# A change to a kernel

A Trainium2 kernel in raw Bass. Each change is traced through the code before it is run; then its result is given, and at the end why.

## The inputs

From the reference program:

~~~python
D_MODEL = 1024
BATCH = 1
SEQ = 512
DEPTH = 1
DEC_BATCH = 1
DEC_SEQ = 256
PAST_LEN = 128
GRID_W = 64
EPS = 1e-6
POOL_WIDTH = D_MODEL // 2
POOL_WINDOWS = (2, 4, 8, 16)
POOL_GROUPS = len(POOL_WINDOWS)
POOL_GROUP_DIM = POOL_WIDTH // POOL_GROUPS
HEAD_DIM = 64
N_Q_HEADS = 8
N_KV_HEADS = 2
GQA_GROUP = N_Q_HEADS // N_KV_HEADS
ATTN_WIDTH = N_Q_HEADS * HEAD_DIM
KV_WIDTH = N_KV_HEADS * HEAD_DIM
MIX_WIDTH = POOL_WIDTH + ATTN_WIDTH
IN_WIDTH = POOL_WIDTH + ATTN_WIDTH + 2 * KV_WIDTH
ROPE_HALF = HEAD_DIM // 2
ROPE_THETA = 10000.0
ATTN_SCALE = 1.0 / math.sqrt(HEAD_DIM)
Q_BLOCK = 128
PEER_HEADS = 8
PEER_NKEYS = 128
PEER_EXPERTS = PEER_NKEYS * PEER_NKEYS
PEER_KEY_DIM = 256
PEER_HALF = PEER_KEY_DIM // 2
PEER_TOPK = 16
PEER_CHUNK = 128
kernel_name = "hymba_pool_gqa_peer_encoder"
_drawn_inputs = setup_inputs
def setup_inputs(seed: int = 0) -> dict:
    key = jax.random.key(seed)
    ks = jax.random.split(key, 15)
    f32 = jnp.float32
    nrm = lambda k, shape, s: jax.random.normal(k, shape, f32) * s
    return {
        "x_prompt": nrm(ks[0], (BATCH, SEQ, D_MODEL), 1.0),
        "x_sample": nrm(ks[1], (DEC_BATCH, DEC_SEQ, D_MODEL), 1.0),
        "norm1_g": 1.0 + nrm(ks[2], (DEPTH, D_MODEL), 0.02),
        "w_in": nrm(ks[3], (DEPTH, D_MODEL, IN_WIDTH), D_MODEL ** -0.5),
        "pool_w": nrm(ks[4], (DEPTH, POOL_GROUPS, POOL_GROUP_DIM, POOL_GROUP_DIM), POOL_GROUP_DIM ** -0.5),
        "pool_scale": 1.0 + nrm(ks[5], (DEPTH, POOL_WIDTH), 0.02),
        "q_norm_g": 1.0 + nrm(ks[6], (DEPTH, HEAD_DIM), 0.02),
        "k_norm_g": 1.0 + nrm(ks[7], (DEPTH, HEAD_DIM), 0.02),
        "w_out": nrm(ks[8], (DEPTH, MIX_WIDTH, D_MODEL), MIX_WIDTH ** -0.5),
        "norm2_g": 1.0 + nrm(ks[9], (DEPTH, D_MODEL), 0.02),
        "peer_wq": nrm(ks[10], (DEPTH, D_MODEL, PEER_HEADS * PEER_KEY_DIM), D_MODEL ** -0.5),
        "peer_subkeys": nrm(ks[11], (DEPTH, PEER_HEADS, 2, PEER_NKEYS, PEER_HALF), PEER_HALF ** -0.5),
        "peer_u": nrm(ks[12], (DEPTH, PEER_EXPERTS, D_MODEL), D_MODEL ** -0.5),
        "peer_v": nrm(ks[13], (DEPTH, PEER_EXPERTS, D_MODEL), PEER_HEADS ** -0.5),
    }
def setup_inputs(seed=0):
    import zlib
    import numpy as np
    out = dict(_drawn_inputs(seed))
    spreads = {}
    factors = {'norm1_g': 2.779, 'pool_scale': 8.216, 'q_norm_g': 8.0, 'k_norm_g': 8.0, 'norm2_g': 21.362}
    for name, (base, spread) in spreads.items():
        noise = np.random.default_rng([zlib.crc32(name.encode()), seed]).standard_normal(out[name].shape)
        drawn = base * np.exp(spread * noise) if base else spread * noise
        out[name] = __import__('jax').numpy.asarray(drawn.astype(out[name].dtype))
    for name, factor in factors.items():
        out[name] = (out[name] * factor).astype(out[name].dtype)
    return out
~~~

## The kernel

This version passes the check below. Parts that the changes do not touch are left out, as marked.

~~~python
import numpy as np
from contextlib import ExitStack
import concourse.bass as bass
from concourse import mybir
P = 128
D = 1024
KD = D // P
SEQ_TILES = ((0, 4), (4, 2))
TT = 6
TOK = TT * P
HALF = TOK // 2
WC = 256
N_WIN, N_WOUT, HEADS = 5, 4, 8
N_W = N_WIN + N_WOUT + HEADS
QK = 640
K_COL, V_COL, POOL_COL = 512, 640, 768
ZW = 1280
NK = 128
TOPK = 16
EPS = 1e-6
LOWEST = -3.4028234663852886e38
GRID_W, ROPE_HALF, ROPE_THETA = 64, 32, 10000.0
WINDOWS = (2, 4, 8, 16)
DT = 4
NDEN, NSPA = DT * P, (TT - DT) * P
BLK = 32
NBLK = NDEN // BLK
SG = 4
NG_DEN = NDEN // SG
CH = 8
RING = 6
DOTS = 2 * NK
SBUF0 = 16512
ITEMS = 2 * DOTS
PARTS = 8 * 15
def group_slab(g):
    return 8 + g * 105 // NG_DEN
def topk_slab(q):
    return q * 80 // PARTS
def dots_by(e):
    return min(5 * max(min(e - 6, 75), 0) // 3 + 11 * max(e - 81, 0) // 4, 243)
def items_by(e):
    return min(ITEMS, dots_by(NK - 1) + (ITEMS - dots_by(NK - 1)) * max(e - 1, 0) // 124)
def slab_at(i):
    return (NK - CH + i) % NK
GELU_LATE = min(e for e in range(NK) if items_by(e) >= DOTS) + 2
class Steps:
    def __init__(self, eng, sem):
        self.eng, self.sem, self.n = eng, sem, 0
    def did(self, instruction):
        instruction.then_inc(self.sem, 1)
        self.n += 1
        return self.n
    def settle(self):
        self.eng.wait_ge(self.sem, self.n)
    def step(self, instruction):
        self.did(instruction)
        self.settle()
    def rewind(self):
        self.settle()
        self.eng.sem_inc(self.sem, -self.n)
        self.n = 0
def build(nc, io):
    F32, F32R, U32 = mybir.dt.float32, mybir.dt.float32r, mybir.dt.uint32
    ALU, ACT, AX = mybir.AluOpType, mybir.ActivationFunctionType, mybir.AxisListType
    ds = bass.ds
    ctx = ExitStack()
    with ctx:
        def sb(name, words, dt=F32):
            return ctx.enter_context(nc.sbuf_tensor(name, [P, words], dt))
        def sem(name):
            return ctx.enter_context(nc.semaphore(name))
        def at(name, word, words, dt=F32):
            return nc.alloc_sbuf_tensor_at(name, [P, words], dt, offset=SBUF0 + 4 * word)
        FTh_ = at("feat_hi", 0, 6144, F32R)
        FTl_ = at("feat_lo", 6144, 6144, F32R)
        Wr_ = at("w_raw", 12288, 4096)
        Wh_ = at("w_hi", 16384, 4096, F32R)
        Wl_ = at("w_lo", 20480, 4096, F32R)
        A_ = at("arena_a", 24576, 17664)
        B_ = at("arena_b", 42240, 5760)
        KV_ = at("keys_values", 48000, 3840, F32R)
        vecs = at("vecs", 51840, 20)
        ident = at("ident", 51864, P)
        iota = at("iota", 51992, P)
        poolw = at("poolw", 52120, 4 * P)
        st = at("stats", 52632, 384)
        iu = at("index_u32", 53016, 192, U32)
        iu2 = at("topk_u32", 24576 + 9728, 512, U32)
        SP_ = at("sparse", 48000, 3840)
        eidx_ = at("expert_ids", 48000 + 2816, 256, U32)
        ring_a, ring_b, ring_c = at("ring_a", 4096, 2048), at("ring_b", 6144 + 4096, 2048), at("ring_c", 16384, 2048)
        ua_hi, ua_lo = at("ua_hi", 24576 + 13312, 1024, F32R), at("ua_lo", 24576 + 14336, 1024, F32R)
        vh_ = at("v_hi_slots", 24576 + 4096, 4096, F32R)
        vla_, vlb_ = at("v_lo_slots_a", 24576 + 8192, 2048, F32R), at("v_lo_slots_b", 24576 + 15360, 2048, F32R)
        Gb_ = at("gates_b", 0, 4096)
        yf_ = at("y_final", 6144, 4096)
        ps = ctx.enter_context(nc.psum_tensor("ps", [P, 8, 512], F32))
        def view(buf, at, *shape):
            n = int(np.prod(shape))
            v = buf[:, at:at + n]
            if len(shape) == 2:
                return v.rearrange("p (a b) -> p a b", a=shape[0])
            if len(shape) == 3:
                return v.rearrange("p (a b c) -> p a b c", a=shape[0], b=shape[1])
            if len(shape) == 4:
                return v.rearrange("p (a b c d) -> p a b c d", a=shape[0], b=shape[1], c=shape[2])
            return v
        FTh, FTl = view(FTh_, 0, KD, TOK), view(FTl_, 0, KD, TOK)
        Wr, Wh, Wl = (view(w, 0, 2, KD, WC) for w in (Wr_, Wh_, Wl_))
        g1, g2, pool_scale = vecs[:, 0:8], vecs[:, 8:16], vecs[:, 16:20]
        y = view(A_, 0, TT, D)
        z = view(A_, 6144, TT, ZW)
        qkr = view(A_, 13824, TT, QK)
        PTh, PTl = (view(w, 0, 2, 4, 2 * P) for w in (Wh_, Wl_))
        qpT = view(A_, 6144, 2, 2, TOK)
        xs = view(A_, 6144, TT, D)
        skT = view(A_, 15360, 16, P)
        xst = view(A_, 6144, KD, TOK)
        pooled = [B_[:, 0:TOK], B_[:, TOK:2 * TOK], B_[:, 0:TOK], A_[:, 1024:1024 + TOK]]
        zn = view(B_, 1536, 2, QK)
        rt = view(B_, 2816, 2, 320)
        rt_dve = view(A_, 0, 2, 320)
        gqk = B_[:, 3456:4096]
        band = view(B_, 4096, 2, 5, P)
        Pb = view(B_, 0, 4, 512)
        kTh, kTl = KV_[:, 0:TOK], KV_[:, TOK:2 * TOK]
        Vh, Vl = view(KV_, 2 * TOK, TT, 192), view(KV_, 2 * TOK + TT * 192, TT, 192)
        Vh2, Vl2 = (v.rearrange("p t (a b) -> p t a b", a=3)[:, :, 0:3:2, :] for v in (Vh, Vl))
        cos = view(B_, 5376, TT, 2, 16)
        sin = view(B_, 5568, TT, 2, 16)
        ss1, rs1, ss2, rs2, tmp6 = (st[:, 6 * i:6 * i + 6] for i in range(5))
        ss10, rs10, tmp10 = st[:, 32:92], st[:, 92:152], st[:, 152:212]
        nmax, rsum, rrec = st[:, 212:224], st[:, 224:236], st[:, 236:248]
        table_word, exp_word = st[:, 264:265], st[:, 265:266]
        ssum8, srec8 = st[:, 248:256], st[:, 256:264]
        def yt(t):
            return y[:, t, :] if t < DT else SP_[:, (t - DT) * D:(t - DT + 1) * D]
        FDh, FDl = view(FTh_, 0, KD, NDEN), view(FTl_, 0, KD, NDEN)
        FSh, FSl = view(FTh_, KD * NDEN, KD, NSPA), view(FTl_, KD * NDEN, KD, NSPA)
        xg = view(A_, 10240, 2, D)
        g2r = B_[:, 4736:5760]
# ... lines 143 to 163 left out
        CV = view(B_, 2368, HEADS, TOPK)
        IDX = view(B_, 2496, 2, P)
        CE = view(B_, 2752, HEADS, TOPK)
# ... lines 167 to 191 left out
        sq1, var1, root1, rstd1_ok = (sem(n) for n in ("sq1", "var1", "root1", "rstd1_ok"))
        z_mm, z_ev = sem("z_mm"), sem("z_ev")
        var10, root10, zn_ok, rope_ok, rope_dve, rope_step = (
            sem(n) for n in ("var10", "root10", "zn_ok", "rope_ok", "rope_dve", "rope_step"))
        pool_mm, pool_ev, mix_mm, mix_hi, mix_lo = (sem(n) for n in ("pool_mm", "pool_ev", "mix_mm", "mix_hi", "mix_lo"))
        qk_tr, k_hi, k_lo, q_hi, q_lo, v_parts = (
            sem(n) for n in ("qk_tr", "k_hi", "k_lo", "q_hi", "q_lo", "v_parts"))
        qk_mm, max_ok, exp_ok, sum_inv, p_ok, p_tr, pt_hi, pt_lo, pv_mm, o_hi, o_lo = (
            sem(n) for n in ("qk_mm", "max_ok", "exp_ok", "sum_inv", "p_ok", "p_tr", "pt_hi", "pt_lo", "pv_mm", "o_hi",
                             "o_lo"))
# ... lines 202 to 210 left out
        gel_out = [sem(f"gel_out{i}") for i in range(3)]
        s_load = [sem(f"s_load{i}") for i in range(2)]
        s_read, oh2_ok, oh1_ok, ohg_ok, g_mm, g_ev = (
            sem(n) for n in ("s_read", "oh2_ok", "oh1_ok", "ohg_ok", "g_mm", "g_ev"))
        g_out = [sem(f"g_out{i}") for i in range(2)]
        ce_ok, ce_exp, gate_ok, gts_ok, par_tr, par_ev = (
            sem(n) for n in ("ce_ok", "ce_exp", "gate_ok", "gts_ok", "par_tr", "par_ev"))
        ids_ok = [sem(f"ids_ok{i}") for i in range(2)]
        row_in = [sem(f"row_in{i}") for i in range(RING)]
        item_ok, hid_gelu = sem("item_ok"), sem("hid_gelu")
        v_in = [sem(f"v_in{i}") for i in range(4)]
        gel_in = [sem(f"gel_in{i}") for i in range(4)]
        G_in = [sem(f"G_in{i}") for i in range(2)]
        a_mul, a_hi, a_lo, v_hi, v_lo, a_mm, acc_done, acc_ev, done = (
            sem(n) for n in ("a_mul", "a_hi", "a_lo", "v_hi", "v_lo", "a_mm", "acc_done", "acc_ev", "done"))
        dve_step, zero_v = sem("dve_step"), sem("zero_v")
        y_tiles = (4, 5, 0, 1, 2, 3)
        score_tiles = (4, 5, 0, 1, 2, 3)
        spilled = {1: 0, 2: 1, 3: 2, 5: 3}
        topk_tiles = (1, 2, 5, 3)
        softmax_tiles = (0, 4, 1, 2, 5, 3)
        softmax_step = {t: topk_slab(30 * i + 29) + 1 for i, t in enumerate(topk_tiles)}
        softmax_step[0] = softmax_step[4] = -1
        flip_slab = {t: softmax_step[t] + 3 if t else 5 for t in range(DT)}
        def groups_in(e):
            return [g for g in range(NG_DEN) if group_slab(g) == e]
        def parts_in(e):
            return [q for q in range(PARTS) if topk_slab(q) == e]
        def score_unit(q):
            return q // 15 * 4 + q % 15 // 3 if q % 15 < 12 and q % 15 % 3 == 0 else None
        x_tiles = [io["x_prompt"][0, P * t:P * t + P, :] for t in range(4)] + \
# ... lines 242 to 251 left out
        def rope_views(t, scratch):
            src = zn[:, t % 2, :].rearrange("p (g a i) -> p g a i", a=2, i=16)
            dst = qkr[:, t, :].rearrange("p (g a i) -> p g a i", a=2, i=16)
            c = cos[:, t, :, :].unsqueeze(1).to_broadcast([P, 10, 2, 16])
            s = sin[:, t, :, :].unsqueeze(1).to_broadcast([P, 10, 2, 16])
            ta, tb = (scratch[:, i, :].rearrange("p (h g i) -> p h g i", g=2, i=16) for i in range(2))
            lo, hi = (src[:, :, a, :].rearrange("p (h g) i -> p h g i", g=2) for a in range(2))
            dlo, dhi = (dst[:, :, a, :].rearrange("p (h g) i -> p h g i", g=2) for a in range(2))
            return ta, tb, ((lo, c, hi, s, ALU.subtract, dlo), (lo, s, hi, c, ALU.add, dhi))
        NG = len(units) // 2
        NU = len(units)
        def pe_split_product(out, lh, ll, rh, rl, first, last):
            nc.tensor.matmul(out, lh, rh, start=first, stop=False)
            nc.tensor.matmul(out, lh, rl, start=False, stop=False)
            return nc.tensor.matmul(out, ll, rh, start=False, stop=last)
        block = ctx.enter_context(nc.Block())
        @block.sync
        def _(sp):
            def load_xt(k):
                sp.dma_start(xst[:, k, :], io["xT"][:, k, :]).then_inc(xt_in[k], 16)
            def load_w(n, slot):
                sp.dma_start(Wr[:, slot, :, :], io["w_all"][ds(n, 1), :, :, :].squeeze(0)).then_inc(w_in[slot], 16)
# ... lines 274 to 285 left out
            for dst, src in smalls:
                sp.dma_start(dst, src).then_inc(small_in, 16)
            for gi in range(2):
                sp.dma_start(band[:, gi, :, :], io["band"][gi]).then_inc(band_in[gi], 16)
# ... lines 290 to 305 left out
            def load_u(e):
                sp.dma_start(ur[e % 3], io["uT"][e]).then_inc(u_in[e % 3], 16)
            sp.wait_ge(y_ev, 6 + 24)
            load_u(0)
            def load_scores(i):
                t, h = topk_tiles[i // 8], i % 8
                sp.dma_start(s_in[:, i % 2, :, :], s_dram[h, :, spilled[t], :].rearrange("p (a b) -> p a b", a=2)
                             ).then_inc(s_load[i % 2], 16)
# ... lines 314 to 334 left out
            def load_v(e):
                sp.dma_start(vr[:, e % 4, :], io["v"][slab_at(e)]).then_inc(v_in[e % 4], 16)
            def load_gel(e):
                sp.dma_start(gel2[:, e % 4, :], gel_dram[slab_at(e)]).then_inc(gel_in[e % 4], 16)
            def load_gates(c, piece):
                b0 = 4 * piece
                sp.dma_start(G2[c % 2][:, b0:b0 + 4, :, :],
                             g_dram[slab_at(CH * c) // CH, :, b0:b0 + 4, :].rearrange("p b (e t) -> p b e t", e=CH)
                             ).then_inc(G_in[c % 2], 16)
# ... lines 344 to 394 left out
            for half in range(2):
                cols = slice(512 * half, 512 * half + 512)
                sp.wait_ge(acc_ev, 2 * DT - 1 + half)
                sp.dma_start(out_tiles[DT - 1][:, cols], yf[:, DT - 1, cols]).then_inc(done, 16)
            sp.wait_ge(done, 16 * (TT + 1))
        @block.scalar
        def _(act):
            act.sem_inc(exp_ok, 3)
            act.sem_inc(z_ev, 6)
            def w_split_hi(n):
                act.wait_ge(w_in[n % 2], 16 * (n // 2 + 1))
                if 2 <= n < 2 + N_WIN:
                    act.wait_ge(z_mm, 6 * (n - 1))
                elif n >= 2:
                    act.wait_ge(y_mm, 6 * (n - 1 - N_WIN))
                nc.scalar.activation(Wh[:, n % 2, :, :], Wr[:, n % 2, :, :], ACT.Copy).then_inc(w_hi, 1)
            act.dma_start(vecs[:, :], io["vecs"]).then_inc(vec_in, 16)
            act.dma_start(xst[:, 0, :], io["xT"][:, 0, :]).then_inc(xt_in[0], 16)
            act.wait_ge(w_half, 16)
            nc.scalar.activation(Wh[:, 0, 0:4, :], Wr[:, 0, 0:4, :], ACT.Copy).then_inc(w_half_hi, 1)
            act.wait_ge(vec_in, 16)
            for k in range(KD):
                if k == 2:
                    act.wait_ge(w_in[0], 16)
                    nc.scalar.activation(Wh[:, 0, 4:8, :], Wr[:, 0, 4:8, :], ACT.Copy).then_inc(w_hi, 1)
                act.wait_ge(xt_in[k], 16)
                nc.scalar.activation(FTh[:, k, :], xst[:, k, :], ACT.Copy, scale=g1[:, k:k + 1]).then_inc(ft_hi, 1)
            w_split_hi(1)
            act.wait_ge(warm, 1)
            for t in range(3):
# ... lines 425 to 427 left out
                nc.scalar.activation(ps[:, 6:8, :], y[:, t, :].rearrange("p (a b) -> p a b", a=2), ACT.Square,
                                     accum_out=ss1[:, t:t + 1]).then_inc(sq1, 1)
            act.wait_ge(var1, 1)
            nc.scalar.activation(rs1, tmp6, ACT.Sqrt).then_inc(root1, 1)
            act.wait_ge(rstd1_ok, 1)
            def z_out(c):
                for t in range(TT):
                    if c == 3 and t == 1:
                        act.wait_ge(var10, 1)
                        nc.scalar.activation(rs10, tmp10, ACT.Sqrt).then_inc(root10, 1)
                    act.wait_ge(z_mm, 6 * c + t + 1)
                    nc.scalar.activation(z[:, t, c * WC:(c + 1) * WC], ps[:, t, 0:WC], ACT.Copy,
                                         scale=rs1[:, t:t + 1]).then_inc(z_ev, 1)
# ... lines 441 to 443 left out
                    w_split_hi(c + 2)
            def pooled_out(gi):
                for q, (t0, n) in enumerate(SEQ_TILES):
                    act.wait_ge(pool_mm, 2 * gi + q + 1)
                    if gi >= 2:
                        act.wait_ge(mix_mm, 2 * (gi - 2) + q + 1)
                    nc.scalar.activation(pooled[gi][:, t0 * P:(t0 + n) * P], ps[:, q + (6 if gi == 3 else 0), 0:n * P],
                                         ACT.Copy).then_inc(pool_ev, 1)
            def mix_out(gi):
                for q, (t0, n) in enumerate(SEQ_TILES):
                    act.wait_ge(mix_mm, 2 * gi + q + 1)
                    nc.scalar.activation(FTh[:, 4 + gi, t0 * P:(t0 + n) * P], ps[:, q + (6 if gi == 3 else 2), 0:n * P],
                                         ACT.Copy, scale=pool_scale[:, gi:gi + 1]).then_inc(mix_hi, 1)
            def flip_out(r):
                act.wait_ge(qk_tr, r + 1)
                dst, b, ok = (kTh, 6, k_hi) if r == 0 else (FTh[:, r - 1, :], 6 - 2 * (r % 2), q_hi)
                nc.scalar.activation(dst[:, 0:512], ps[:, b, :], ACT.Copy).then_inc(ok, 1)
                nc.scalar.activation(dst[:, 512:768], ps[:, b + 1, 0:256], ACT.Copy).then_inc(ok, 1)
            nc.scalar.activation(exp_word, vecs[:, 0:1], ACT.Exp)
            act.wait_ge(zero_v, 2)
            nc.scalar.activation(Vh2, z[:, :, V_COL:V_COL + P].rearrange("p t (a b) -> p t a b", a=2),
                                 ACT.Copy).then_inc(v_parts, 1)
            pooled_out(0)
            flip_out(0)
            flip_out(1)
            pooled_out(1)
            mix_out(0)
            flip_out(2)
            pooled_out(2)
            mix_out(1)
            flip_out(3)
            mix_out(2)
            flip_out(4)
            def pt_out(j, u):
                n = SEQ_TILES[units[u][0]][1]
                if u % 2 == 0:
                    act.wait_ge(pv_mm, j * NG + (u // 2 + 1))
                act.wait_ge(p_tr, j * NU + (u + 5))
                nc.scalar.activation(PTh[:, u // 2 % 2, 0:n, (u % 2) * P:(u % 2 + 1) * P],
                                     ps[:, 3 + u % 3, 0:n * P].rearrange("p (a b) -> p a b", a=n),
                                     ACT.Copy).then_inc(pt_hi, 1)
            def o_out(j, q):
                t0, n = SEQ_TILES[q]
                act.wait_ge(pv_mm, j * NG + (last_group[q] + 3))
                nc.scalar.activation(FTh[:, ds(j, 1), t0 * P:(t0 + n) * P].squeeze(1), ps[:, 6 + q, 0:n * P],
                                     ACT.Copy).then_inc(o_hi, 1)
            def pair(j, first=False):
                for u, (q, hh, t) in enumerate(units):
# ... lines 492 to 516 left out
            def flipped(i):
                k = i % 8
                act.wait_ge(xn_tr, i + 1)
                nc.scalar.activation(FSh[:, k, :] if i < 8 else FDh[:, k, :],
                                     ps[:, 4 + i % 4, 0:NSPA if i < 8 else NDEN], ACT.Copy,
                                     scale=g2[:, k:k + 1]).then_inc(xn_hi, 1)
# ... lines 523 to 533 left out
            for t in (0, 2):
                nc.scalar.activation(xs[:, t, :], yt(t), ACT.Copy, scale=rs2[:, t:t + 1]).then_inc(xs_act, 1)
            for i in range(8, 16):
                flipped(i)
            act.dma_start(y_dram.rearrange("t p d -> p t d"), y[:, 0:DT, :]).then_inc(y_out, 16)
            w_split_hi(10)
            def q_out(h, n):
                act.wait_ge(qp_mm, 4 * h + n + 1)
                dst = qpT[:, h % 2, n % 2, :]
                nc.scalar.activation(dst[:, NDEN:TOK] if n < 2 else dst[:, 0:NDEN],
                                     ps[:, n, 0:NSPA if n < 2 else NDEN], ACT.Copy).then_inc(qp_ev, 1)
            def score_out(h, i):
                t, b = score_tiles[i], 4 + (6 * h + i) % 4
                act.wait_ge(s_mm, 6 * h + i + 1)
                if i == 1 and h >= 2:
                    act.wait_ge(s_out[h % 2], 16 * (h // 2))
                dst = s_sb[:, h % 2, spilled[t], :] if t in spilled else s_early[:, h, t // 4, :]
                nc.scalar.activation(dst, ps[:, b, 0:256], ACT.Copy,
                                     scale=rs2[:, t:t + 1] if t >= DT else 1.0).then_inc(s_ev, 1)
            def u_split_hi(e):
                act.wait_ge(u_in[e % 3], 16 * (e // 3 + 1))
                nc.scalar.activation(uh[e % 3], ur[e % 3], ACT.Copy).then_inc(u_hi, 1)
            for h in range(HEADS):
                if h >= 2:
# ... lines 558 to 572 left out
                if h + 11 < N_W:
                    act.wait_ge(w_in[(h + 11) % 2], 16 * ((h + 11) // 2 + 1))
                    act.wait_ge(qp_mm, 4 * h + 4)
                    nc.scalar.activation(Wh[:, (h + 11) % 2, :, :], Wr[:, (h + 11) % 2, :, :],
                                         ACT.Copy).then_inc(w_hi, 1)
                if h == 5:
                    u_split_hi(0)
# ... lines 580 to 595 left out
            def gates_out(g):
                b = g // 8
                act.wait_ge(g_mm, g + 1)
                if g % 8 == 0 and b >= 2:
                    act.wait_ge(g_out[b % 2], 64 * (b // 2))
                nc.scalar.activation(Gst[:, b % 2, :, (g % 8) * SG:(g % 8 + 1) * SG], G_ps[g % 2],
                                     ACT.Copy).then_inc(g_ev, 1)
            def exp_of(t):
                act.wait_ge(ce_ok, softmax_tiles.index(t) + 1)
                e = gts[:, t - DT, :, :] if t >= DT else CE
                nc.scalar.activation(e, e, ACT.Exp).then_inc(ce_exp, 1)
            def v_split_hi(e):
                act.wait_ge(v_in[e % 4], 16 * (e // 4 + 1))
                nc.scalar.activation(vh[:, e % 4, :], vr[:, e % 4, :], ACT.Copy).then_inc(v_hi, 1)
            def a_split_hi(e):
                act.wait_ge(a_mul, e + 1)
                nc.scalar.activation(Ah[:, e % 2, :], Aw[:, e % 2, :], ACT.Copy).then_inc(a_hi, 1)
            def store_g(b, piece):
                c0 = 4 * piece
                act.wait_ge(g_ev, 8 * b + 8)
                act.dma_start(g_dram[c0:c0 + 4, :, b, :].rearrange("c p x -> p c x"),
                              Gst[:, b % 2, CH * c0:CH * (c0 + 4), :].rearrange("p (c e) t -> p c (e t)", c=4)
                              ).then_inc(g_out[b % 2], 16)
# ... lines 619 to 650 left out
            def gelu_hid(chunk):
                act.wait_ge(item_ok, DOTS if chunk else 192)
                h_ = hid[:, 1, 64:P] if chunk else SP_[:, 2560:2752]
                nc.scalar.activation(h_, h_, ACT.Gelu).then_inc(hid_gelu, 1)
# ... lines 655 to 657 left out
                if 1 <= e < NK - 1:
                    a_split_hi(e + 1)
                if e + 3 < NK:
                    v_split_hi(e + 3)
                if e + 7 < NK:
                    act.wait_ge(v_lo, e + 4)
                    act.dma_start(vr[:, (e + 7) % 4, :], io["v"][slab_at(e + 7)]).then_inc(v_in[(e + 7) % 4], 16)
                if e == 4:
                    gelu_hid(0)
                if e == GELU_LATE:
                    gelu_hid(1)
        @block.gpsimd
        def _(pool):
            for v in (Vh, Vl):
                nc.gpsimd.memset(v.bitcast(F32), 0.0).then_inc(zero_v, 1)
            steps = Steps(pool, rope_step)
            for t in range(0, TT, 2):
                pool.wait_ge(zn_ok, t // 2 + 1)
                ta, tb, turns = rope_views(t, rt)
                for a, c, b, s, op, dst in turns:
                    steps.did(nc.gpsimd.tensor_tensor(ta, a, c, ALU.mult))
                    steps.step(nc.gpsimd.tensor_tensor(tb, b, s, ALU.mult))
                    ins = nc.gpsimd.tensor_tensor(dst, ta, tb, op)
                    if op == ALU.subtract:
                        steps.step(ins)
                ins.then_inc(rope_ok, 1)
                pool.wait_ge(rope_ok, t // 2 + 1)
            def scale(j):
                for u, (q, hh, t) in enumerate(units):
                    n = SEQ_TILES[q][1]
                    pool.wait_ge(sum_inv, j * NU + (u + 1))
                    nc.gpsimd.tensor_tensor(Pb[:, u % 4, 0:n * P], Pb[:, u % 4, 0:n * P],
                                            rrec[:, u:u + 1].to_broadcast([P, n * P]), ALU.mult).then_inc(p_ok, 1)
            with pool.Fori(0, 4) as j:
                scale(j)
            pool.wait_ge(rstd2_ok, 1)
            pool.wait_ge(qp_mm, 4)
            pool.wait_ge(g2_in, 16)
            for s in range(2):
                nc.gpsimd.tensor_tensor(xg[:, s, :], yt(DT + s), g2r, ALU.mult).then_inc(xg_mul, 1)
                pool.wait_ge(xg_mul, s + 1)
                nc.gpsimd.tensor_tensor(xg[:, s, :], xg[:, s, :], rs2[:, DT + s:DT + s + 1].to_broadcast([P, D]),
                                        ALU.mult).then_inc(xg_ok, 1)
            v_rows = io["v"].rearrange("a b d -> (a b) d")
            def gather(n):
                m = n % DOTS
                if n < DOTS:
                    s, j = m // P, m % P
                    if j % 64 == 0:
                        pool.wait_ge(ids_ok[s], j // 64 + 1)
                else:
                    s, j = m % 2, m // 2
                if n >= RING:
                    pool.wait_ge(item_ok, n - RING + 1)
                nc.gpsimd.indirect_dma_start(
                    out=ring[n % RING], out_offset=None, in_=io["u_rows"] if n < DOTS else v_rows,
                    in_offset=bass.IndirectOffsetOnAxis(ap=eidx[:, s, j:j + 1], axis=0)).then_inc(row_in[n % RING], 16)
            pool.wait_ge(qp_mm, 4 * HEADS)
            before_v = dots_by(NK - 1)
            for n in range(before_v + 2):
                gather(n)
            sent = before_v + 2
            for e in range(NK):
                while sent < min(ITEMS, items_by(e) + 3):
                    gather(sent)
                    sent += 1
        @block.vector
        def _(dve):
# ... lines 726 to 730 left out
            def w_split_lo(n):
                dve.wait_ge(w_hi, n + 1)
                tt(Wl[:, n % 2, :, :], Wr[:, n % 2, :, :], Wh[:, n % 2, :, :].bitcast(F32),
                   ALU.subtract).then_inc(w_lo, 1)
            def newton(r, root, a, tmp, ok):
                dve.wait_ge(root, 1)
                steps.step(nc.vector.reciprocal(r, r))
                steps.step(tt(tmp[1], r, r, ALU.mult))
                steps.step(tt(tmp[1], tmp[1], a, ALU.mult))
                steps.step(ts(tmp[1], tmp[1], -0.5, 1.5, ALU.mult, ALU.add))
                return tt(r, r, tmp[1], ALU.mult)
            dve.wait_ge(w_half_hi, 1)
            tt(Wl[:, 0, 0:4, :], Wr[:, 0, 0:4, :], Wh[:, 0, 0:4, :].bitcast(F32), ALU.subtract).then_inc(w_half_lo, 1)
            for k in range(KD):
                if k == 2:
# ... lines 746 to 749 left out
                nc.vector.scalar_tensor_tensor(FTl[:, k, :], xst[:, k, :], g1[:, k:k + 1],
                                               FTh[:, k, :].bitcast(F32), ALU.mult, ALU.subtract).then_inc(ft_lo, 1)
            w_split_lo(1)
            for t in range(3, TT):
# ... lines 754 to 759 left out
            dve.wait_ge(sq1_dve, 3)
            ts(tmp6, ss1, 1.0 / D, EPS, ALU.mult, ALU.add).then_inc(var1, 1)
            newton(rs1, root1, tmp6, (None, ss1), None).then_inc(rstd1_ok, 1)
            for n in range(2, 4):
# ... lines 764 to 793 left out
            def mix_rest(gi):
                for q, (t0, n) in enumerate(SEQ_TILES):
                    dve.wait_ge(mix_hi, 2 * gi + q + 1)
                    nc.vector.scalar_tensor_tensor(
                        FTl[:, 4 + gi, t0 * P:(t0 + n) * P], ps[:, q + (6 if gi == 3 else 2), 0:n * P],
                        pool_scale[:, gi:gi + 1],
                        FTh[:, 4 + gi, t0 * P:(t0 + n) * P].bitcast(F32), ALU.mult, ALU.subtract).then_inc(mix_lo, 1)
            def q_rest(r):
                for i, (b, c) in enumerate(((0, 512), (1, 256))):
                    dve.wait_ge(q_hi, 2 * (r - 1) + i + 1)
                    tt(FTl[:, r - 1, b * 512:b * 512 + c], ps[:, 6 - 2 * (r % 2) + b, 0:c],
                       FTh[:, r - 1, b * 512:b * 512 + c].bitcast(F32), ALU.subtract).then_inc(q_lo, 1)
            dve.wait_ge(v_parts, 1)
            tt(Vl2, z[:, :, V_COL:V_COL + P].rearrange("p t (a b) -> p t a b", a=2), Vh2.bitcast(F32),
               ALU.subtract).then_inc(v_parts, 1)
            for b, c in ((0, 512), (1, 256)):
                dve.wait_ge(k_hi, b + 1)
                tt(kTl[:, b * 512:b * 512 + c], ps[:, 6 + b, 0:c], kTh[:, b * 512:b * 512 + c].bitcast(F32),
                   ALU.subtract).then_inc(k_lo, 1)
            q_rest(1)
            mix_rest(0)
            q_rest(2)
            mix_rest(1)
            q_rest(3)
            mix_rest(2)
            q_rest(4)
            def row_max(j, u):
                n = SEQ_TILES[units[u][0]][1]
                dve.wait_ge(qk_mm, j * NU + (u + 1))
                nc.vector.tensor_reduce(nmax[:, u:u + 1], ps[:, u % 3, 0:n * P], AX.X, ALU.max,
                                        negate=True).then_inc(max_ok, 1)
            def pt_rest(j, u):
                n = SEQ_TILES[units[u][0]][1]
                g, cols = u // 2 % 2, slice((u % 2) * P, (u % 2 + 1) * P)
                dve.wait_ge(pt_hi, j * NU + (u + 1))
                tt(PTl[:, g, 0:n, cols], ps[:, 3 + u % 3, 0:n * P].rearrange("p (a b) -> p a b", a=n),
                   PTh[:, g, 0:n, cols].bitcast(F32), ALU.subtract).then_inc(pt_lo, 1)
            def o_rest(j, q):
                t0, n = SEQ_TILES[q]
                dve.wait_ge(o_hi, j * 2 + (q + 1))
                tt(FTl[:, ds(j, 1), t0 * P:(t0 + n) * P].squeeze(1), ps[:, 6 + q, 0:n * P],
                   FTh[:, ds(j, 1), t0 * P:(t0 + n) * P].squeeze(1).bitcast(F32), ALU.subtract).then_inc(o_lo, 1)
            def pair(j, first=False):
                if first:
# ... lines 838 to 862 left out
            def flipped_rest(i):
                k, n = i % 8, NSPA if i < 8 else NDEN
                hi, lo = (FSh, FSl) if i < 8 else (FDh, FDl)
                dve.wait_ge(xn_hi, i + 1)
                nc.vector.scalar_tensor_tensor(lo[:, k, :], ps[:, 4 + i % 4, 0:n], g2[:, k:k + 1],
                                               hi[:, k, :].bitcast(F32), ALU.mult, ALU.subtract).then_inc(xn_lo, 1)
            for c in range(N_WOUT):
                for i, t in enumerate(y_tiles):
                    dve.wait_ge(y_mm, 6 * c + i + 1)
                    cols = slice(c * WC, (c + 1) * WC)
                    tt(yt(t)[:, cols], yt(t)[:, cols], ps[:, t, 0:WC], ALU.add).then_inc(y_ev, 1)
                if c < 3:
                    w_split_lo(7 + c)
# ... lines 876 to 888 left out
            def topk_0(s, si):
                for p in range(2):
                    steps.did(nc.vector.max(sv[:, p, 0:8], s[:, p, :]))
                steps.settle()
                for p in range(2):
                    steps.did(nc.vector.max_index(si[:, p, 0:8], sv[:, p, 0:8], s[:, p, :]))
                    steps.did(nc.vector.match_replace(s_cut[:, p, :], sv[:, p, 0:8], s[:, p, :], LOWEST))
                steps.settle()
                for p in range(2):
                    steps.did(nc.vector.max(sv[:, p, 8:16], s_cut[:, p, :]))
            def topk_1(si, cv):
                steps.settle()
                for p in range(2):
                    steps.did(nc.vector.max_index(si[:, p, 8:16], sv[:, p, 8:16], s_cut[:, p, :]))
                steps.did(tt(comb[:, 0:128].rearrange("p (a b) -> p a b", a=TOPK),
                             sv[:, 0, :].unsqueeze(2).to_broadcast([P, TOPK, 8]),
                             sv[:, 1, 0:8].unsqueeze(1).to_broadcast([P, TOPK, 8]), ALU.add))
                steps.did(tt(comb[:, 128:136], sv[:, 1, 8:16], sv[:, 0, 0:1].to_broadcast([P, 8]), ALU.add))
                steps.settle()
                steps.did(nc.vector.max(cv[:, 0:8], comb))
            def topk_2(ci, cv):
                steps.settle()
                steps.did(nc.vector.max_index(ci[:, 0:8], cv[:, 0:8], comb))
                steps.did(nc.vector.match_replace(comb_cut, cv[:, 0:8], comb, LOWEST))
                steps.settle()
                steps.step(nc.vector.max(cv[:, 8:16], comb_cut))
                steps.did(nc.vector.max_index(ci[:, 8:16], cv[:, 8:16], comb_cut))
            def decode_0(b):
                steps.settle()
                steps.did(ts(ab_u[:, 0, :], ci_u[b], 3, 15, ALU.logical_shift_right, ALU.bitwise_and))
                steps.did(ts(ab_u[:, 1, :], ci_u[b], 7, None, ALU.bitwise_and))
                steps.did(ts(t_u, ci_u[b], 4, 8, ALU.logical_shift_right, ALU.bitwise_and))
                steps.did(nc.vector.tensor_copy(sif, si_u[b]))
                steps.settle()
                steps.step(tt(ab_u[:, 1, :], ab_u[:, 1, :], t_u, ALU.bitwise_or))
                steps.did(nc.vector.tensor_copy(jf.rearrange("p a h k -> p a (h k)"), ab_u))
            def decode(p, idx):
                steps.settle()
                steps.step(tt(eq, jf[:, p, :, :].unsqueeze(3).to_broadcast([P, 4, TOPK, TOPK]),
                              iota[:, 0:TOPK].unsqueeze(1).unsqueeze(1).to_broadcast([P, 4, TOPK, TOPK]),
                              ALU.is_equal))
                steps.step(tt(eq, eq, sif[:, :, p, :].unsqueeze(2).to_broadcast([P, 4, TOPK, TOPK]), ALU.mult))
                steps.did(nc.vector.tensor_reduce(idx.rearrange("p (h k) -> p h k", h=4), eq, AX.X, ALU.add))
            def best(t, h):
                return CV[:, h, :] if t < DT else cvs[:, t - DT, h, :]
            def keys_of(t, p, quad):
                cols = slice(64 * quad, 64 * quad + 64)
                return IDX[:, p, cols] if t < DT else idxs[:, t - DT, p, cols]
            def expert_ids(t, quad):
                s, cols = t - DT, slice(64 * quad, 64 * quad + 64)
                steps.settle()
                nc.vector.scalar_tensor_tensor(eidx[:, s, cols], idxs[:, s, 0, cols], float(NK), idxs[:, s, 1, cols],
                                               ALU.mult, ALU.add).then_inc(ids_ok[s], 1)
            def u_split_lo(e):
                dve.wait_ge(u_hi, e + 1)
                tt(ul[e % 3], ur[e % 3], uh[e % 3].bitcast(F32), ALU.subtract).then_inc(u_lo, 1)
            def topk_now(t, h):
                b = t // 4
# ... lines 947 to 974 left out
            def softmax_first(t):
                src, e = (cvs[:, t - DT, :, :], gts[:, t - DT, :, :]) if t >= DT else (CV, CE)
                if 1 <= t < DT:
                    dve.wait_ge(par_tr, t)
                tt(e, src, src[:, :, 0:1].to_broadcast([P, HEADS, TOPK]), ALU.subtract).then_inc(ce_ok, 1)
            def softmax_rest(t):
                e = gts[:, t - DT, :, :] if t >= DT else CE
                dve.wait_ge(ce_exp, softmax_tiles.index(t) + 1)
                steps.step(nc.vector.tensor_reduce(ssum8, e, AX.X, ALU.add))
                steps.step(nc.vector.reciprocal(srec8, ssum8))
                tt(e, e, srec8.unsqueeze(2).to_broadcast([P, HEADS, TOPK]), ALU.mult
                   ).then_inc(gts_ok if t >= DT else gate_ok, 1)
            def one_hots(g):
                t = g // 32
                dve.wait_ge(par_ev, t + 1)
                if g >= 4:
                    dve.wait_ge(g_mm, g - 3)
                c = (g % 32) * SG
                tt(oh_2[:, g % 4, :, :], iota[:, :].unsqueeze(1).to_broadcast([P, SG, P]),
                   par[:, t % 2, 1, c:c + SG].unsqueeze(2).to_broadcast([P, SG, P]), ALU.is_equal
                   ).then_inc(oh2_ok, 1)
            def take_params(t):
                dve.wait_ge(par_tr, t + 1)
                if t >= 2:
                    dve.wait_ge(ohg_ok, 32 * (t - 1))
                nc.vector.tensor_copy(par[:, t % 2, :, :],
                                      ps[:, 6, 0:384].rearrange("p (a b) -> p a b", a=3)).then_inc(par_ev, 1)
# ... lines 1002 to 1022 left out
            def dot(n):
                s, j = n // P, n % P
                dve.wait_ge(row_in[n % RING], 16 * (n // RING + 1))
                nc.vector.scalar_tensor_tensor(ring[n % RING], ring[n % RING], 1.0, xg[:, s, :], ALU.mult, ALU.mult,
                                               accum_out=hid[:, s, j:j + 1]).then_inc(item_ok, 1)
            def weighted_add(n):
                s, j = n % 2, (n - DOTS) // 2
                dve.wait_ge(row_in[n % RING], 16 * (n // RING + 1))
                if n >= DOTS + 2:
                    dve.wait_ge(item_ok, n - 1)
                nc.vector.scalar_tensor_tensor(yt(DT + s), ring[n % RING], hid[:, s, j:j + 1], yt(DT + s),
                                               ALU.mult, ALU.add).then_inc(item_ok, 1)
            def weights_of(chunk):
                dve.wait_ge(gts_ok, 2)
                dve.wait_ge(hid_gelu, chunk + 1)
                flat = SP_[:, 2304 + 192:2560] if chunk else SP_[:, 2304:2304 + 192]
                h_ = SP_[:, 2560 + 192:2816] if chunk else SP_[:, 2560:2560 + 192]
                steps.step(tt(h_, h_, flat, ALU.mult))
            def v_split_lo(e):
                dve.wait_ge(v_hi, e + 1)
                tt(vl[e % 4], vr[:, e % 4, :], vh[:, e % 4, :].bitcast(F32), ALU.subtract).then_inc(v_lo, 1)
            def weigh(e):
                if e < CH:
# ... lines 1046 to 1056 left out
            def a_split_lo(e):
                dve.wait_ge(a_hi, e + 1)
                tt(Al[:, e % 2, :], Aw[:, e % 2, :], Ah[:, e % 2, :].bitcast(F32), ALU.subtract).then_inc(a_lo, 1)
            softmax_first(0)
            softmax_first(4)
# ... lines 1062 to 1119 left out
            for i in range(2 * DT):
                t, cols = i // 2, slice((i % 2) * 512, (i % 2 + 1) * 512)
                dve.wait_ge(acc_done, i + 1)
                tt(yf[:, t, cols], yf[:, t, cols], ps[:, (i + 4) % 8, :], ALU.add).then_inc(acc_ev, 1)
        @block.tensor
        def _(pe):
            mm = nc.tensor.matmul
            pe.sem_inc(p_tr, 4)
            pe.sem_inc(pv_mm, 2)
            pe.wait_ge(zero_v, 2)
            for i in range(18):
                last = mm(ps[:, 7, :], KV_[:, 2 * TOK:2 * TOK + P], KV_[:, 2 * TOK:2 * TOK + 512], start=True, stop=True)
# ... lines 1132 to 1161 left out
                                for s in range(max(t - 1, 0), min(t + 2, n))]
                        for m, (s, kind) in enumerate(srcs):
                            last = mm(ps[:, q + (6 if gi == 3 else 0), t * P:(t + 1) * P],
                                      z[:, t0 + s, POOL_COL + gi * P:POOL_COL + (gi + 1) * P],
                                      band[:, gi % 2, kind, :], start=m == 0, stop=m == len(srcs) - 1)
                    last.then_inc(pool_mm, 1)
            def group_map(gi):
                for q, (t0, n) in enumerate(SEQ_TILES):
                    pe.wait_ge(pool_ev, 2 * gi + q + 1)
                    if gi:
                        pe.wait_ge(mix_lo, 2 * (gi - 1) + q + 1)
                    mm(ps[:, q + (6 if gi == 3 else 2), 0:n * P], poolw[:, gi * P:(gi + 1) * P],
                       pooled[gi][:, t0 * P:(t0 + n) * P], start=True, stop=True).then_inc(mix_mm, 1)
            def flip_qk(r):
                if r == 2:
                    pe.wait_ge(k_lo, 2)
                elif r >= 3:
                    pe.wait_ge(q_lo, 2 * (r - 2))
                col = K_COL if r == 0 else (r - 1) * P
                for t in range(TT):
                    last = nc.tensor.transpose(ps[:, 6 - 2 * (r % 2) + t // 4, (t % 4) * P:(t % 4 + 1) * P],
                                               qkr[:, t, col:col + P], ident[:, :])
                last.then_inc(qk_tr, 1)
            pe.wait_ge(small_in, 16 * len(smalls))
            pe.wait_ge(z_ev, 6 + 30)
            windows(0)
            pe.wait_ge(rope_ok, TT // 2)
            pe.wait_ge(rope_dve, TT // 2)
            flip_qk(0)
            flip_qk(1)
            windows(1)
            group_map(0)
            flip_qk(2)
            windows(2)
            group_map(1)
            flip_qk(3)
            group_map(2)
            flip_qk(4)
            pe.wait_ge(k_lo, 2)
            pe.wait_ge(q_lo, 2)
            def scores(j, u):
                q, hh, t = units[u]
                t0, n = SEQ_TILES[q]
                rows, cols = slice(64 * hh, 64 * hh + 64), slice((t0 + t) * P, (t0 + t + 1) * P)
                keys = slice(t0 * P, (t0 + n) * P)
                pe.wait_ge(exp_ok, j * NU + (u + 1))
                pe_split_product(ps[:, u % 3, 0:n * P], FTh[rows, j, cols], FTl[rows, j, cols], kTh[rows, keys],
                                 kTl[rows, keys], True, True).then_inc(qk_mm, 1)
            def flip(j, u):
                n = SEQ_TILES[units[u][0]][1]
                pe.wait_ge(p_ok, j * NU + (u + 1))
                pe.wait_ge(pt_lo, j * NU + (u + 1))
                for s in range(n):
                    last = nc.tensor.transpose(ps[:, 3 + u % 3, s * P:(s + 1) * P],
                                               Pb[:, u % 4, s * P:(s + 1) * P], ident[:, :])
                last.then_inc(p_tr, 1)
            def values(j, g):
                q, hh, t = units[2 * g]
                t0, n = SEQ_TILES[q]
                pe.wait_ge(pt_lo, j * NU + (2 * g + 5))
                pe.wait_ge(o_lo, j * 2 + (q + 1))
                feats = slice(64 * hh, 64 * hh + P)
                for s in range(n):
                    last = pe_split_product(ps[:, 6 + q, t * P:(t + 2) * P], Vh[:, t0 + s, feats],
                                            Vl[:, t0 + s, feats], PTh[:, g % 2, s, :], PTl[:, g % 2, s, :],
                                            hh == s == 0, hh == 1 and s == n - 1)
                last.then_inc(pv_mm, 1)
# ... lines 1229 to 1289 left out
            def key_scores(h, i):
                t, n = score_tiles[i], 6 * h + i
                if n >= 4:
                    pe.wait_ge(s_ev, n - 3)
                for p in range(2):
                    last = mm(ps[:, 4 + n % 4, p * P:(p + 1) * P], qpT[:, h % 2, p, t * P:(t + 1) * P],
                              skT[:, 2 * h + p, :], start=True, stop=True)
                last.then_inc(s_mm, 1)
# ... lines 1298 to 1326 left out
            def gate_table(g):
                pe.wait_ge(oh2_ok, g + 1)
                pe.wait_ge(ohg_ok, g + 1)
                if g >= 2:
                    pe.wait_ge(g_ev, g - 1)
                for n in range(SG):
                    last = mm(ps[:, 4 + g % 2, n * P:(n + 1) * P], oh_2[:, g % 4, n, :], oh_g[:, g % 4, n, :],
                              start=True, stop=True)
                last.then_inc(g_mm, 1)
            def flip_params(t):
                if t == 0:
                    pe.wait_ge(s_ev, 6 * HEADS)
                else:
                    pe.wait_ge(par_ev, t)
                pe.wait_ge(gate_ok, t + 1)
                for n in range(2):
                    nc.tensor.transpose(ps[:, 6, n * P:(n + 1) * P], IDX[:, n, :], ident[:, :])
                nc.tensor.transpose(ps[:, 6, 2 * P:3 * P], B_[:, 2752:2880], ident[:, :]).then_inc(par_tr, 1)
# ... lines 1345 to 1380 left out
def tables():
# ... lines 1382 to 1397 left out
    return dict(ident=np.eye(P, dtype=f), iota=np.tile(np.arange(P, dtype=f), (P, 1)),
                rope=np.ascontiguousarray(rope), band=band)
def kernel(**inputs):
# ... lines 1401 to 1411 left out
    data = dict(
# ... lines 1413 to 1416 left out
        gqk=np.concatenate([np.tile(a["q_norm_g"][0], 8), np.tile(a["k_norm_g"][0], 2)]),
# ... lines 1418 to 1425 left out
    data = {k: np.ascontiguousarray(v) for k, v in data.items()}
    nc = bacc.Bacc("TRN2", target_bir_lowering=False, num_devices=1)
    f32 = mybir.dt.float32
    io = {k: nc.dram_tensor("in_" + k, v.shape, f32, kind="ExternalInput").ap() for k, v in data.items()}
    scratch = dict(s_dram=(HEADS, P, 4, 256), g_dram=(NK // CH, P, NBLK, CH * BLK), gel_dram=(NK, P, NDEN), y_dram=(DT, P, D))
    io.update({k: nc.dram_tensor(k, s, f32, kind="Internal").ap() for k, s in scratch.items()})
    outs = dict(y_prompt=(1, 512, D), y_sample=(1, 256, D))
    io.update({k: nc.dram_tensor(k, s, f32, kind="ExternalOutput").ap() for k, s in outs.items()})
# ... lines 1434 to 1437 left out
~~~

## The check

Each version is built for the chip and then run in the instruction-level simulator with its race detector on. The run must end, and the outputs must be finite and agree with the reference within bounds. A version can fail by a data race, a semaphore race, a deadlock, NaN or inf, wrong values, a read of memory that it has not written, or a refusal by the build. The simulator fills memory that was never written with NaN and refuses most reads of bytes that still belong to an earlier tile. The race detector takes semaphore waits and drains, with what follows from them, as order. Queue order serves between TensorE's matmuls and transposes, except in the row-tile case below; on another engine it does not order a compute instruction's write after an earlier compute instruction's read, whatever the distance. It also counts as data races, when nothing orders them, two engines on one PSUM bank and 32-partition quadrant, reads included; two matmuls from different row tiles of one tiling mode into one bank and quadrant; and two Pool instructions in which different Q7 cores both read or both write the same 16 partitions, the cores being counted from each operand's start partition. A wait on an engine's compute instruction covers its earlier compute instructions. Most reads of SBUF or PSUM bytes last written under another tensor's name are refused, padding included.

## Change 1, to the kernel above

~~~diff
--- before.py
+++ after.py
@@ -80,6 +80,7 @@
         A_ = at("arena_a", 24576, 17664)
         B_ = at("arena_b", 42240, 5760)
         KV_ = at("keys_values", 48000, 3840, F32R)
+        KP_ = at("keys_padded", 24576 + 2048, 3072, F32R)
         vecs = at("vecs", 51840, 20)
         ident = at("ident", 51864, P)
         iota = at("iota", 51992, P)
@@ -124,7 +125,7 @@
         gqk = B_[:, 3456:4096]
         band = view(B_, 4096, 2, 5, P)
         Pb = view(B_, 0, 4, 512)
-        kTh, kTl = KV_[:, 0:TOK], KV_[:, TOK:2 * TOK]
+        k_padded = view(KP_, 0, 2, 2, TOK)
         Vh, Vl = view(KV_, 2 * TOK, TT, 192), view(KV_, 2 * TOK + TT * 192, TT, 192)
         Vh2, Vl2 = (v.rearrange("p t (a b) -> p t a b", a=3)[:, :, 0:3:2, :] for v in (Vh, Vl))
         cos = view(B_, 5376, TT, 2, 16)
@@ -223,7 +224,7 @@
         G_in = [sem(f"G_in{i}") for i in range(2)]
         a_mul, a_hi, a_lo, v_hi, v_lo, a_mm, acc_done, acc_ev, done = (
             sem(n) for n in ("a_mul", "a_hi", "a_lo", "v_hi", "v_lo", "a_mm", "acc_done", "acc_ev", "done"))
-        dve_step, zero_v = sem("dve_step"), sem("zero_v")
+        dve_step, zero_v, zero_k = sem("dve_step"), sem("zero_v"), sem("zero_k")
         y_tiles = (4, 5, 0, 1, 2, 3)
         score_tiles = (4, 5, 0, 1, 2, 3)
         spilled = {1: 0, 2: 1, 3: 2, 5: 3}
@@ -456,9 +457,16 @@
                                          ACT.Copy, scale=pool_scale[:, gi:gi + 1]).then_inc(mix_hi, 1)
             def flip_out(r):
                 act.wait_ge(qk_tr, r + 1)
-                dst, b, ok = (kTh, 6, k_hi) if r == 0 else (FTh[:, r - 1, :], 6 - 2 * (r % 2), q_hi)
-                nc.scalar.activation(dst[:, 0:512], ps[:, b, :], ACT.Copy).then_inc(ok, 1)
-                nc.scalar.activation(dst[:, 512:768], ps[:, b + 1, 0:256], ACT.Copy).then_inc(ok, 1)
+                if r == 0:
+                    for b, c in ((0, 512), (1, 256)):
+                        for hh in range(2):
+                            rows = slice(64 * hh, 64 * hh + 64)
+                            nc.scalar.activation(k_padded[rows, 0, hh, b * 512:b * 512 + c], ps[rows, 6 + b, 0:c],
+                                                 ACT.Copy).then_inc(k_hi, 1)
+                    return
+                dst, b = FTh[:, r - 1, :], 6 - 2 * (r % 2)
+                nc.scalar.activation(dst[:, 0:512], ps[:, b, :], ACT.Copy).then_inc(q_hi, 1)
+                nc.scalar.activation(dst[:, 512:768], ps[:, b + 1, 0:256], ACT.Copy).then_inc(q_hi, 1)
             nc.scalar.activation(exp_word, vecs[:, 0:1], ACT.Exp)
             act.wait_ge(zero_v, 2)
             nc.scalar.activation(Vh2, z[:, :, V_COL:V_COL + P].rearrange("p t (a b) -> p t a b", a=2),
@@ -670,6 +678,9 @@
         def _(pool):
             for v in (Vh, Vl):
                 nc.gpsimd.memset(v.bitcast(F32), 0.0).then_inc(zero_v, 1)
+            pool.wait_ge(var1, 1)
+            nc.gpsimd.memset(k_padded[64:P, :, 0, :].bitcast(F32), 0.0).then_inc(zero_k, 1)
+            nc.gpsimd.memset(k_padded[0:64, :, 1, :].bitcast(F32), 0.0).then_inc(zero_k, 1)
             steps = Steps(pool, rope_step)
             for t in range(0, TT, 2):
                 pool.wait_ge(zn_ok, t // 2 + 1)
@@ -807,9 +818,11 @@
             tt(Vl2, z[:, :, V_COL:V_COL + P].rearrange("p t (a b) -> p t a b", a=2), Vh2.bitcast(F32),
                ALU.subtract).then_inc(v_parts, 1)
             for b, c in ((0, 512), (1, 256)):
-                dve.wait_ge(k_hi, b + 1)
-                tt(kTl[:, b * 512:b * 512 + c], ps[:, 6 + b, 0:c], kTh[:, b * 512:b * 512 + c].bitcast(F32),
-                   ALU.subtract).then_inc(k_lo, 1)
+                dve.wait_ge(k_hi, 2 * b + 2)
+                for hh in range(2):
+                    rows, cols = slice(64 * hh, 64 * hh + 64), slice(b * 512, b * 512 + c)
+                    tt(k_padded[rows, 1, hh, cols], ps[rows, 6 + b, 0:c], k_padded[rows, 0, hh, cols].bitcast(F32),
+                       ALU.subtract).then_inc(k_lo, 1)
             q_rest(1)
             mix_rest(0)
             q_rest(2)
@@ -1174,7 +1187,7 @@
                        pooled[gi][:, t0 * P:(t0 + n) * P], start=True, stop=True).then_inc(mix_mm, 1)
             def flip_qk(r):
                 if r == 2:
-                    pe.wait_ge(k_lo, 2)
+                    pe.wait_ge(k_lo, 4)
                 elif r >= 3:
                     pe.wait_ge(q_lo, 2 * (r - 2))
                 col = K_COL if r == 0 else (r - 1) * P
@@ -1197,16 +1210,16 @@
             flip_qk(3)
             group_map(2)
             flip_qk(4)
-            pe.wait_ge(k_lo, 2)
+            pe.wait_ge(k_lo, 4)
+            pe.wait_ge(zero_k, 2)
             pe.wait_ge(q_lo, 2)
             def scores(j, u):
                 q, hh, t = units[u]
                 t0, n = SEQ_TILES[q]
-                rows, cols = slice(64 * hh, 64 * hh + 64), slice((t0 + t) * P, (t0 + t + 1) * P)
-                keys = slice(t0 * P, (t0 + n) * P)
+                cols, keys = slice((t0 + t) * P, (t0 + t + 1) * P), slice(t0 * P, (t0 + n) * P)
                 pe.wait_ge(exp_ok, j * NU + (u + 1))
-                pe_split_product(ps[:, u % 3, 0:n * P], FTh[rows, j, cols], FTl[rows, j, cols], kTh[rows, keys],
-                                 kTl[rows, keys], True, True).then_inc(qk_mm, 1)
+                pe_split_product(ps[:, u % 3, 0:n * P], FTh[:, j, cols], FTl[:, j, cols], k_padded[:, 0, hh, keys],
+                                 k_padded[:, 1, hh, keys], True, True).then_inc(qk_mm, 1)
             def flip(j, u):
                 n = SEQ_TILES[units[u][0]][1]
                 pe.wait_ge(p_ok, j * NU + (u + 1))
~~~

### Trace

1. The hunks in order.
- New tensor `KP_` ("keys_padded", F32R), words 24576+2048 onward, 3072 words.
- `kTh, kTl` in `KV_` give way to `k_padded = view(KP_, 0, 2, 2, TOK)`, shape [P, part, hh, 768].
- New semaphore `zero_k`.
- `flip_out(0)` on ScalarE: four half-partition copies from banks 6 and 7, `k_hi` +4.
- GpSimd: wait `var1 >= 1`, two memsets of the complementary halves, `zero_k` +2.
- VectorE: four subtractions, waits `k_hi >= 2, 4`, `k_lo` +4.
- `flip_qk(2)` waits `k_lo >= 4`.
- TensorE waits `k_lo >= 4` and `zero_k >= 2`; `scores` contracts over 128 rows.

2. Placement. 2·2·768 = 3072, so the view fits. `KP_` lies at words 2048..5119 of `A_`. `y = view(A_, 0, TT, D)` covers words 0..6143, so `KP_` overlays `y` tiles 2, 3 and 4 exactly. `rt_dve` (0..639) and `pooled[3]` (1024..1791) lie below it, `z` and `xst` (from 6144) above. No space is added.

3. Is `y` free when the memsets run? The ScalarE `Square` reads `y[:, t, :]` for t = 0..2 and increments `sq1`. VectorE handles t = 3..5 and then runs `dve.wait_ge(sq1_dve, 3)` before `ts(tmp6, ss1, ...).then_inc(var1, 1)`. The pool's wait on `var1` therefore covers VectorE's reads of tiles 3 and 4. That `ts` reads `ss1[:, 0:3]`, which the ScalarE squares write, so the passing code must order `sq1` before it; the wait itself is in left-out lines. Tile 2's read is then covered too. `rt_dve` and `pooled[3]` already overwrite tiles 0 and 1, so `y` is dead during attention. The residual `yt(t) + ps` needs a refill under `arena_a`; that DMA and its waits are left out. Whether it comes after the last `scores` read of `KP_` cannot be read off the printed lines.

4. Who writes each byte of `k_padded`, under its own name? ScalarE writes part 0: rows 0:64 of hh 0 and rows 64:128 of hh 1, columns 0:512 and 512:768. VectorE writes part 1 over the same ranges. The memsets write rows 64:128 of hh 0 and rows 0:64 of hh 1, both parts. Every byte is written once, and the three writers are disjoint. ScalarE's writes follow `qk_tr`, which follows `z_ev`, `rstd1_ok` and `var1`, so they also come after the last read of `y`.

5. Counts on `k_hi` and `k_lo`. ScalarE order: (b0,h0)=1, (b0,h1)=2, (b1,h0)=3, (b1,h1)=4. VectorE waits 2 for bank 6 and 4 for bank 7. After 2, ScalarE has finished bank 6 and moves to bank 7 while VectorE reads bank 6, so no bank is shared. After 4 ScalarE is done with both. `k_lo` ends at 4. `flip_qk(2)` writes banks 6 − 0 = 6 and 7 and waits for 4, which covers all eight reads. Every wait on `k_hi`, `k_lo` and `zero_k` is reachable; `var1` reaches 1 without help from the pool, since VectorE's path needs only `zero_v` by way of TensorE's warm-up, and that comes before the pool's new wait.

6. Operand legality. In each `tt`, `out`, the PSUM input and the SBUF input start at the same partition (0 or 64), with one PSUM input. The ScalarE copies write F32R, as the copies to `FTh` do, which is the dtype of `KP_`. The memsets touch SBUF only, through an F32 bitcast.

7. Values in `scores`. `FTh[:, j, cols]` holds two heads, rows 0:64 and 64:128. For hh = 0 the product over rows 64:128 meets zeros, for hh = 1 rows 0:64 do, so the sum equals the former 64-row product provided the other half is finite. It is written in full by `flip_out(j+1)`. `o_out(j, q)` overwrites `FTh[:, j, sequence q]` after `pv_mm` reaches the last group of q, and that is after all scores of q for both heads. Output [128, n·128] is at most 512 columns, one bank. All scores now use the full array, so no row-tile conflict arises.

8. The two new memsets as neighbours on GpSimd. First: `k_padded[64:P, :, 0, :]`, start partition 64, 64 partitions. Second: `k_padded[0:64, :, 1, :]`, start partition 0. No wait lies between them. With cores counted from each operand's start partition, the first has cores 0..3 writing partitions 64..127 and the second has cores 0..3 writing 0..63. They share no partitions, so this pair is clean.

9. The memsets against the earlier pool work. `for v in (Vh, Vl): nc.gpsimd.memset(...)` covers all 128 partitions, core k on 16k..16k+15. Core 4 writes partitions 64..79 there; in the first new memset core 0 writes 64..79. Are they ordered? The pool waits on `var1`, not on `zero_v`. A chain exists if `var1` follows `zero_v`: TensorE waits `zero_v >= 2` before the warm-up matmuls, ScalarE runs `act.wait_ge(warm, 1)` before its squares, and `var1` follows those squares by step 3. So the `V` memsets are ordered before the new ones, given that `warm` is raised by the warm-up matmul in left-out lines.

10. The memsets against the later pool work. The next instruction is `nc.gpsimd.tensor_tensor(ta, a, c, ALU.mult)`, 128 partitions from partition 0, preceded only by `pool.wait_ge(zn_ok, t // 2 + 1)`. It writes `rt` on partitions 64..79 with core 4. The memset of `k_padded[64:P]` writes partitions 64..79 with core 0, and likewise 80..127 with cores 1..3 against 5..7. Does anything order them? `zero_k` is waited on only by TensorE, after `flip_qk(4)`, which lies after `rope_ok`, so it comes later than the rope work. `zn_ok` comes from VectorE, which has no printed wait on `zero_k`. The pool itself never waits on `zero_k`. The Trainium skill, "GPSIMD Engine Reference", states that consecutive Pool instructions are not a barrier between the Q7 cores. The check counts two Pool instructions in which different cores both write the same 16 partitions as a data race; it speaks of partitions, not bytes, so the distinct addresses of `rt` and `KP_` do not close it. The second memset, starting at 0, uses the same cores as the rope instruction and is harmless.

11. Weighing. Counts, coverage, banks and values close in steps 4 to 7. Step 3 leaves the refill of `y` unseen, which is only a possibility and would come later. Step 10 rests on printed lines: no semaphore orders the partition-64 memset before the first rope multiply, on any schedule. The forecast is a data race between `memset(k_padded[64:P, :, 0, :])` and `tensor_tensor(ta, a, c)` on GpSimd, met before attention starts.

Verdict before the run: it fails with a data race (chance of passing: 17 in 100).

### Result

The version failed with a data race.

~~~text
RaceCondition: Serialization hazard (Pool instruction with Q7 core 0 writing SBUF partitions 64-79 then Pool instruction with Q7 core 4 writing SBUF partitions 64-79): the earlier instruction is Pool instruction #7 and engine Pool is only synchronized with Pool instructions through #6 when the current instruction issues; two Q7 cores both reading, or both writing, the same 16 SBUF partitions at the same time can corrupt data and hang the Pool engine (seen on trn2 hardware). Make the Pool engine wait for the earlier instruction's completion before it issues the current one.
Earlier instruction:
I-5062 :  PL Memset wait:S[var1]>=1 out=[dt.float32@keys_padded_57_set+196608:[[3072, 64], [1536, 2], [1, 768]]] mode=Const constant=0  update:S[zero_k]++1
Current instruction:
I-5065 :  PL TensorTensor wait:S[zn_ok]>=1 out=[dt.float32@arena_b_55_set+2816:[[5760, 128], [1, 320]]] in=[dt.float32@arena_b_55_set+1536:[[5760, 128], [32, 20], [1, 16]], dt.float32@arena_b_55_set+5376:[[5760, 128], [0, 10], [1, 32]]] op=AluOpType.mult  update:S[rope_step]++1
~~~

## Trying a fix

Step 10 found this fault: I-5062, Pool #7, is its partition-64 memset, with core 0 on partitions 64-79, and I-5065 is the first rope multiply, with core 4 there. Pool must wait for `zero_k` to reach 2 before the rope loop.

~~~diff
--- before.py
+++ after.py
@@ -682,4 +682,5 @@
             nc.gpsimd.memset(k_padded[64:P, :, 0, :].bitcast(F32), 0.0).then_inc(zero_k, 1)
             nc.gpsimd.memset(k_padded[0:64, :, 1, :].bitcast(F32), 0.0).then_inc(zero_k, 1)
+            pool.wait_ge(zero_k, 2)
             steps = Steps(pool, rope_step)
             for t in range(0, TT, 2):
~~~

Both increments of `zero_k` come from memsets already issued, so the wait is reachable and orders them before every rope instruction; TensorE's wait for 2 is unchanged, and no space is added. The open risk is the one left by step 3: the refill of `y` tiles 2 and 3 in left-out lines may overwrite `KP_` before the last `scores` read, a fault that the first would have hidden. A pass is more likely than not. Chance of passing: 73 in 100.

The patched version passed the check.

The pass confirms the cause, and the patch cures the fault: Pool now waits for the memset's completion. "Pool must wait for `zero_k` to reach 2" asks for more than the race needs: the first increment is the faulting memset's, and step 10 clears the second. What it gives up beyond that need is overlap of the second memset with the first rope multiply. The forecast's refill risk was a guess at left-out lines; no fault appeared. The patched version was not run on a chip.

## Why change 1 failed

The deciding rule comes from the message and the check's statement: two Q7 cores writing the same 16 partitions without an order between them is a race, even at different addresses. Before the change, the Pool instructions ahead of the rope multiply were the `Vh` and `Vl` memsets, which start at partition 0 as it does, so each core kept its own partitions. The message reports that such a pair can corrupt data and hang the Pool engine, as seen on trn2; this kernel was not run on a chip.

The trace in hindsight. Step 10 decided it and holds.

Steps 3 (`sq1` wait, refill of `y`), 5 and 9 (`warm`) and 7 (`units`, `last_group`) rested on left-out lines. "Only synchronized with Pool instructions through #6" speaks of the moment when the rope multiply issues, after its `zn_ok` wait, so it does not show step 9's order at the memset; the patched version leaves that pair as it was and passes, which bears the order out in the simulator. The trace named no second fault. The patched version keeps the same overlay on `y` and passes, which settles step 3's doubt in the simulator only.

To carry over. When a change adds a GpSimd compute instruction, count its cores from the start partition of each operand and compare them with those of the Pool compute instructions before and after it, which may start elsewhere. Where different cores write, or different cores read, the same 16 partitions, check that Pool itself is ordered after the earlier one's completion, by its own wait or an explicit drain, or through the waits of other engines.
